# A change to a kernel

A Trainium2 kernel in raw Bass. Each change is traced through the code before it is run; then its result is given, and at the end why.

## The inputs

From the reference program:

~~~python
D_MODEL = 1024
BATCH = 1
SEQ = 2048
DEPTH = 1
D_MIX = D_MODEL
DN_WIDTH = D_MIX // 2
DN_HEADS = 4
DN_HEAD_DIM = DN_WIDTH // DN_HEADS
DN_CONV = 4
DN_CHUNK = 64
CF_WIDTH = D_MIX - DN_WIDTH
CF_KERNEL = 31
IN_COLS = 4 * DN_WIDTH + 2 * DN_HEADS + 2 * CF_WIDTH
N_GROUPS = 8
EXPERTS_PER_GROUP = 8
N_EXPERTS = N_GROUPS * EXPERTS_PER_GROUP
TOP_K = 2
D_EXPERT = D_MODEL // 2
MOE_BLOCK = 128
EPS = 1e-6
N_MOD = 6
kernel_name = "hybrid_deltanet_conformer_hmoe_block"
F32 = jnp.float32
_drawn_inputs = setup_inputs
def setup_inputs(seed: int = 0) -> dict:
    key = jax.random.key(seed)
    ks = jax.random.split(key, 32)
    L, D = DEPTH, D_MODEL
    nrm = lambda k, shape, s: jax.random.normal(k, shape, F32) * s
    gain = lambda k, shape: 1.0 + 0.02 * jax.random.normal(k, shape, F32)
    dt = jnp.exp(jax.random.uniform(ks[7], (L, DN_HEADS), F32) * (math.log(0.1) - math.log(1e-3)) + math.log(1e-3))
    return {
        "x": nrm(ks[0], (BATCH, SEQ, D), 1.0),
        "c": nrm(ks[1], (BATCH, D), 1.0),
        "w_ada": nrm(ks[2], (L, D, N_MOD * D), 0.5 * D ** -0.5),
        "b_ada": nrm(ks[3], (L, N_MOD * D), 0.02),
        "norm_pre_mix": gain(ks[4], (L, D)),
        "norm_post_mix": gain(ks[5], (L, D)),
        "w_in": nrm(ks[6], (L, D, IN_COLS), D ** -0.5),
        "dn_conv_w": nrm(ks[8], (L, DN_CONV, 3 * DN_WIDTH), DN_CONV ** -0.5),
        "dn_a_log": jnp.log(jax.random.uniform(ks[9], (L, DN_HEADS), F32, 1.0, 16.0)),
        "dn_dt_bias": dt + jnp.log(-jnp.expm1(-dt)),
        "dn_norm_w": gain(ks[10], (L, DN_HEAD_DIM)),
        "cf_pw1_b": nrm(ks[11], (L, 2 * CF_WIDTH), 0.02),
        "cf_dw_w": nrm(ks[12], (L, CF_KERNEL, CF_WIDTH), CF_KERNEL ** -0.5),
        "cf_dw_b": nrm(ks[13], (L, CF_WIDTH), 0.02),
        "cf_ln_w": gain(ks[14], (L, CF_WIDTH)),
        "cf_ln_b": nrm(ks[15], (L, CF_WIDTH), 0.02),
        "w_out": nrm(ks[16], (L, D_MIX, D), D_MIX ** -0.5),
        "norm_pre_ffn": gain(ks[17], (L, D)),
        "norm_post_ffn": gain(ks[18], (L, D)),
        "w_router_group": nrm(ks[19], (L, D, N_GROUPS), D ** -0.5),
        "b_router_group": nrm(ks[20], (L, N_GROUPS), 0.01),
        "w_router_expert": nrm(ks[21], (L, D, N_EXPERTS), D ** -0.5),
        "b_router_expert": nrm(ks[22], (L, N_EXPERTS), 0.01),
        "w_gate": nrm(ks[23], (L, N_EXPERTS, D, D_EXPERT), D ** -0.5),
        "w_up": nrm(ks[24], (L, N_EXPERTS, D, D_EXPERT), D ** -0.5),
        "w_down": nrm(ks[25], (L, N_EXPERTS, D_EXPERT, D), D_EXPERT ** -0.5),
    }
def setup_inputs(seed=0):
    import zlib
    import numpy as np
    out = dict(_drawn_inputs(seed))
    spreads = {}
    factors = {'cf_ln_b': 2.693, 'norm_post_ffn': 8.0, 'b_router_expert': 2.887}
    for name, (base, spread) in spreads.items():
        noise = np.random.default_rng([zlib.crc32(name.encode()), seed]).standard_normal(out[name].shape)
        drawn = base * np.exp(spread * noise) if base else spread * noise
        out[name] = __import__('jax').numpy.asarray(drawn.astype(out[name].dtype))
    for name, factor in factors.items():
        out[name] = (out[name] * factor).astype(out[name].dtype)
    return out
~~~

## The kernel

This version passes the check below. Parts that the changes do not touch are left out, as marked.

~~~python
import itertools
from contextlib import ExitStack
import numpy as np
import concourse.bass as bass
from concourse import mybir
from concourse.alu_op_type import AluOpType as ALU
P = 128
SEQ, D = 2048, 1024
NCH = SEQ // P
KD = D // P
HEADS, HD = 4, 128
DNW = HEADS * HD
CFW = D - DNW
# ... lines 14 to 20 left out
NG, EPG = 8, 8
NE = NG * EPG
NR = NG + NE
# ... lines 24 to 26 left out
ROOT_D = float(D) ** 0.5
# ... lines 28 to 39 left out
I_COLS = I_STEP + STEPS + 1
INV = LEVELS - 1
FREED = INV - 1
# ... lines 43 to 48 stand in the diff
FREE_ROW = 1 << 14
BUSY_TABLE, BUSY_FIRST, BUSY_ROWS, BUSY_LAST = 8, 5, 1, 10
SCRATCH = "Internal"
WIN_COLS, WOUT_COLS, LATE_COLS = KD * IN_COLS, KD * D, 2 * QKVG * P + KD * P
# ... lines 53 to 65 left out
C_ID, C_UI, C_US, C_LS, C_ONE, C_LV = 0, 1, 2, 3, 4, 5
C_MATS = 5 + LEVELS
R_ADA, R_NPM, R_NPF = 0, 6 * D, 7 * D
R_DNN = 8 * D
R_ALOG, R_DT, R_RB = R_DNN + HD, R_DNN + HD + HEADS, R_DNN + HD + 2 * HEADS
R_COLS = R_RB + NR
# ... lines 72 to 76 left out
def rows(side):
# ... lines 78 to 89 left out
def over_cols(ap, n):
    return ap.unsqueeze(2).to_broadcast([ap.shape[0], ap.shape[1], n])
def over_heads(ap, n):
    return ap.unsqueeze(1).to_broadcast([ap.shape[0], n, ap.shape[1]])
def build_mixer(nc, t, r, dram):
    sems = []
    with ExitStack() as own:
        def sb(name, shape, dt=F32):
            return own.enter_context(nc.sbuf_tensor(name, shape, dt))
# ... lines 99 to 101 left out
        xin = t.scratch[:, 0:D]
        junk = sb("junk", [P, D], BF16)
        hT = t.scratch[:, D:2 * D].rearrange("p (k c) -> p k c", k=KD)
        pre = t.scratch[:, 2 * D:].rearrange("p (g c) -> p g c", g=QKVG)
# ... lines 106 to 111 left out
        h2n = sb("h2n", [P, D])
        sq = cv[:, 0:HEADS, :]
        x1 = sb("x1", [P, D])
# ... lines 115 to 145 left out
        lgs = sb("lgs", [P, NR])
        adab = sb("ada_bias", [P, 4 * KD])
        cact, selc = sb("c_act", [P, KD]), sb("tile_rows", [P, 1])
        wa = [t.wout[:, 4 * u:4 * u + 4, :].rearrange("p a (b c) -> p (a b) c", c=512) for u in range(2)]
# ... lines 150 to 155 stand in the diff
        pj = [ps("pj0_ps", [P, 4, P]), ps("pj1_ps", [P, 4, P])]
        misc = ps("misc_ps", [P, 512])
# ... lines 158 to 160 left out
        pjf = [bank[:].rearrange("p a b -> p (a b)") for bank in pj]
        wideT = wide[:].rearrange("p (k c) -> p k c", k=KD)
        ada_part, ada_sum = wide[:, 0:512], wide[:, 512:1024]
        e_cn, e_col, e_rows, e_ids = pjf[1][:, 0:NE], pjf[1][0:NE, NE:NE + 1], pjf[1][:, P:P + 2 * NE], pjf[1][0:1, 2 * P:2 * P + 2]
        m_ssq, m_gate = misc[:, 0:8], misc[:, 8:16]
        m_mean, m_lnr, m_lg, m_var = misc[:, 128:256], misc[:, 256:384], misc[:, 384:384 + NR], misc[:, 40:41]
# ... lines 167 to 170 left out
        (cfa_evac, cfb_evac, q_evac, k_evac, v_evac, z_evac) = map(sem, (
            "cfa_evac", "cfb_evac", "q_evac", "k_evac", "v_evac", "z_evac"))
# ... lines 173 to 204 left out
        ONCE = {name: (signal, n + 1) for signal, names in (
            (vector_once, ("bias_cleared", "selc_set", "masks_placed", "masks_set", "adab_set", "params_set", "scale1_0", "scale1_1",
                           "scale2_0", "scale2_1", "router_set", "early_tot", "picked", "first_ready", "h2T_late")),
            (tensor_once, ("adab_ps", "shift_ps", "early_ps", "picked_ps")), (scalar_once, ("c_silu", "decay_exp")))
            for n, name in enumerate(names)}
        wa_in = [sem(f"w_ada_in{n}") for n in range(ADA_FIRST)]
        win_in = [sem(f"w_in_in{n}") for n in range(6)]
        wout_in = [sem("w_out_in0"), sem("w_out_in1")]
        ada_ps, part_read, sum_ps, sum_read, g2_out = map(sem, (
            "ada_ps", "ada_part_read", "ada_sum_ps", "ada_sum_read", "g2_out"))
# ... lines 215 to 226 left out
        ITEMS = ((COL_CFA, 1, cfa_ps, v_evac, 0), (COL_CFB, 0, cfb_ps, z_evac, 0),
                 (0, 1, q_ps, cfa_evac, 1), (DNW, 0, k_ps, cfb_evac, 1), (2 * DNW, 1, v_ps, q_evac, 1))
        def slot_of(n):
            return n if n < ADA_FIRST else n % 2
        block = own.enter_context(nc.Block())
        @block.sync
        def _(sp):
# ... lines 234 to 242 left out
            def stores(i):
# ... lines 244 to 246 left out
                sp.dma_start(chunk(h2d, i), h2n[:]).then_inc(h2n_out, 16)
# ... lines 248 to 251 left out
            def load_ada(n):
                u = slot_of(n)
                if n >= ADA_FIRST:
                    sp.wait_ge(ada_ps, n - 3 if n < ADA_FIRST + 2 else n - 1)
                sp.dma_start(wa[u], dram["w_ada"].rearrange("(k p) n -> p k n", p=P)[
                    :, :, n * 512:(n + 1) * 512]).then_inc(wa_in[u], 16)
# ... lines 258 to 260 left out
            for n in range(ADA_FIRST):
                load_ada(n)
            for n, (first, last) in enumerate(WIN_PARTS):
                if n == 4:
                    load_x(1)
                    sp.wait_ge(ada_ps, 3)
# ... lines 267 to 279 stand in the diff
                stores(i)
            sp.wait_ge(lg_out, 16 * EARLY)
# ... lines 282 to 287 stand in the diff
            stores(NCH - 2)
            load_xr(NCH - 1)
            sp.wait_ge(o_ss, NCH)
# ... lines 291 to 310 stand in the diff
                for k in range(KD):
                    col = k % (P // PT) * PT
                    mm = pe.matmul(ada_part[col:col + PT, :], cact[:, k:k + 1].to_broadcast([P, PT]), wa[u][:, k, :],
                                   start=(k < P // PT), stop=(k >= P // PT and not (biased and col == 0)))
                if biased:
                    pe.wait_ge(bias_in, 16)
                    mm = pe.matmul(ada_part[0:PT, :], ident[:, n:n + 1].to_broadcast([P, PT]), bias, start=False, stop=True)
                mm.then_inc(ada_ps, 1)
            def ada_total(n):
                pe.wait_ge(part_read, n + 1)
                pe.wait_ge(sum_read, n)
                pe.wait_ge(*ONCE["selc_set"])
                pe.wait_ge(*ONCE["adab_set"])
                m, u = n // 2, n % 2
                if m < 2:
                    for k in range(4):
                        mm = pe.matmul(ada_sum[:, k:k + 1], pb[u][:, k * P:(k + 1) * P], selc[:], start=True, stop=True)
                elif m in (3, 4):
                    for k in range(KD):
                        mm = pe.matmul(ada_sum[rows(u), k:k + 1], pb[u].rearrange("p (q k) -> p k q", k=KD)[:, k, :],
                                       selc[:], start=True, stop=True)
                else:
                    mm = pe.matmul(ada_sum, selc[:].to_broadcast([P, P]), pb[u], start=True, stop=True)
                mm.then_inc(sum_ps, 1)
            def front_transposes(j):
                pe.wait_ge(xn_ready, j + 1)
                pe.wait_ge(v_evac, j)
                pe.wait_ge(z_evac, j)
# ... lines 339 to 341 left out
            def project(j, first, last):
                for g in range(first, last):
                    col, bank, written, reader, same = ITEMS[g // 4]
# ... lines 345 to 350 left out
                    for k in range(KD):
                        mm = pe.matmul(pj[bank][:, g % 4, :], t.win[:, k, col + (g % 4) * P:col + (g % 4 + 1) * P],
# ... lines 353 to 355 left out
            def project_z(j, part):
# ... lines 357 to 359 left out
                for k in range(KD):
                    mm = pe.matmul(pjf[part][:, 0:ZH], hT[:, k, :], t.win[:, k, COL_Z + part * ZH:COL_Z + (part + 1) * ZH],
# ... lines 362 to 364 left out
            def decays(j):
# ... lines 366 to 369 left out
                pe.matmul(m_gate[:, 4:8], t.cst[:, C_ONE, :], g4, start=True, stop=True).then_inc(gates_ps, 1)
# ... lines 371 to 393 left out
            def ln_mean(i):
                pe.wait_ge(csum_ready, i + 1)
                pe.wait_ge(ssn_ready, i + 1)
                pe.matmul(m_mean, t.cst[:, C_ONE, :], csum, start=True, stop=True).then_inc(mean_ps, 1)
            def ln_var(i):
                pe.wait_ge(vsum_ready, i + 1)
                pe.matmul(m_var, lnsq[:, 0, :], t.cst[:, C_ONE, 0:1], start=True, stop=True).then_inc(var_ps, 1)
            def ln_spread(i):
                pe.wait_ge(lnd_ready, i + 1)
                pe.matmul(m_lnr, t.cst[:, C_ONE, :], lnd, start=True, stop=True).then_inc(lnr_ps, 1)
# ... lines 404 to 463 left out
            def last_elimination(i):
# ... lines 465 to 468 left out
                for h, half in in_turns(l, l + 1):
                    bank, slot = placed(l, l + 1)[h, half]
                    pe.matmul(b56[rows(half), bank, slot * BK:(slot + 1) * BK], N_of(l, h, half), V_of(l, h, half),
                              start=True, stop=True)
                for h, half in in_turns(l, l + 1):
# ... lines 474 to 476 left out
                    mm = pe.matmul(b56[rows(half), bank, (2 + slot) * BK:(3 + slot) * BK], V_of(l, h, half),
                                   N_of(l, h, half), start=True, stop=True)
                mm.then_inc(el_ps, 1)
            def last_p(i):
                pe.wait_ge(dn_ready, (i + 1) * INV)
                pe.sem_inc(inverse_step, 1)
                for h in range(HEADS):
                    mm = pe.matmul(b56[rows(1), 0, h * BK:(h + 1) * BK], KX[rows(0), h, :],
                                   DN[rows(0), h // 2, (h % 2) * BK:(h % 2 + 1) * BK], start=True, stop=True)
                mm.then_inc(p6_ps, 1)
            def last_n(i):
                pe.wait_ge(p6_ready, i + 1)
                pe.sem_inc(inverse_step, 1)
                for h in range(HEADS):
                    mm = pe.matmul(b56[rows(0), 1, h * BK:(h + 1) * BK], P6[rows(1), h, :], M[rows(1), h, BK:P],
# ... lines 492 to 523 left out
                    pe.matmul(wide[:, half * 512:(half + 1) * 512], mixT[:, k, :],
                              t.wout[:, k, half * 512:(half + 1) * 512], start=(k == HEADS), stop=False)
            def project_out(i, first, last):
# ... lines 527 to 538 stand in the diff
                                       t.wout[:, k, half * 512:(half + 1) * 512], start=(k == HEADS), stop=(k == HEADS - 1))
                if not first:
                    mm.then_inc(mix_ps, 1)
# ... lines 542 to 547 left out
            def router(i, lns, rows_T=mixT):
                pe.wait_ge(h2T_ready, i + 1)
                pe.wait_ge(cfn_ready, lns)
                for k in range(KD):
                    if isinstance(i, int) and i == NCH - 1 and k == KD // 2:
                        pe.wait_ge(*ONCE["h2T_late"])
                    mm = pe.matmul(m_lg, rows_T[:, k, :], t.wr[:, k, :], start=(k == 0), stop=(k == KD - 1))
                mm.then_inc(lg_ps, 1)
            def router_transposes_aside(i):
                pe.wait_ge(x1_ready, i + 1)
                pe.wait_ge(z_evac, NCH)
                hv = x1[:].rearrange("p (q k) -> p k q", k=KD)
                for k in range(KD):
# ... lines 561 to 574 stand in the diff
                j = i + 1
                if not (isinstance(i, int) and i == 0):
                    keys(i)
                ada_turn(i, 7)
                if front:
                    project(j, 0, 4)
                ada_turn(i, 8)
                if front:
                    project(j, 4, 6)
                scores(i)
                if front:
# ... lines 586 to 591 left out
                ada_turn(i, 9)
                queries_on_state(i)
                if front:
                    project(j, 8, 10)
                done = 10
                for l, groups in enumerate(BESIDE):
                    if l < INV - 1:
# ... lines 599 to 606 stand in the diff
                        ln_spread(i)
                    if front:
# ... lines 609 to 615 left out
                if front:
                    project(j, 18, 19)
                last_n(i)
                if front:
                    project(j, 19, 20)
                new_values(i)
                if front:
                    project_z(j, 0)
                state_and_output(i)
                if front:
# ... lines 626 to 631 left out
                if front:
                    decays(j)
            def filled(n, wide_cols=False):
                for _ in range(n):
                    if wide_cols:
# ... lines 637 to 642 stand in the diff
                pe.matmul(e_cn, t.cst[:, C_ONE, :], t.c.tot, start=True, stop=True)
                pe.matmul(e_col, t.c.tot, t.cst[:, C_ONE, 0:1], start=True, stop=True).then_inc(tensor_once, 1)
            def first_rows():
                pe.wait_ge(*ONCE["picked"])
                for n in range(2):
                    pe.matmul(e_rows[:, n * NE:(n + 1) * NE], first_at[0:NE, n:n + 1].to_broadcast([NE, P]),
                              t.cst[0:NE, C_ID, 0:NE], start=True, stop=True)
                pe.wait_ge(early_in, 80)
                pe.matmul(e_ids, t.iop[0:NE, :], first_at[0:NE, :], start=True, stop=True).then_inc(tensor_once, 1)
# ... lines 652 to 672 stand in the diff
                ln_spread(i)
                last_elimination(i)
# ... lines 675 to 687 left out
                filled(4)
# ... lines 689 to 692 left out
            pe.matmul(ada_sum[:, 0:2 * KD], barow, ident[0:2 * KD, 0:2 * KD], start=True, stop=True).then_inc(tensor_once, 1)
# ... lines 694 to 722 left out
        def _(act):
# ... lines 724 to 748 left out
            def front_qkv(j, n, written, evac):
# ... lines 750 to 753 left out
                act.copy(pre[:, 4 * n:4 * n + 4, DNT - 1:], bank[:]).then_inc(evac, 1)
            def front_z(j):
# ... lines 756 to 761 left out
                act.copy(bar, pjf[1][:, DNW - ZH:ZH]).then_inc(z_evac, 1)
# ... lines 763 to 783 left out
            def key_squares(i):
                act.wait_ge(kr_ps, i + 1)
                act.wait_ge(dS_ps, i)
                act.copy(krow[:], b5[:]).then_inc(k_copied, 1)
# ... lines 788 to 805 left out
            def first_evac(i):
                act.wait_ge(d0_ps, i + 1)
                act.copy(DN0[:, :, 0:BK], b5[:, 0:2, :].rearrange("p a (b c) -> p (a b) c", b=2)).then_inc(d0_ready, 1)
            def level_evac(i, l):
                act.wait_ge(el_ps, i * INV + l + 1)
                if l < INV - 1:
                    act.wait_ge(v_ready, i * FREED + l + 1)
                    ins = act.copy(DN[:], b56[:, :, 0:4 * BK])
                else:
                    act.wait_ge(vn_ps, i)
                    act.copy(DN[rows(0), :, 0:2 * BK], b56[rows(0), :, 2 * BK:4 * BK])
                    act.copy(M[rows(0), :, 0:BK].rearrange("p (b s) c -> p b s c", b=2),
                             b56[rows(0), :, 0:2 * BK].rearrange("p b (s c) -> p b s c", s=2))
                    for bank in range(2):
                        ins = act.copy(M[rows(1), 2 * (1 - bank):2 * (2 - bank), BK:P],
                                       b56[rows(1), bank, 0:2 * BK].rearrange("p (s c) -> p s c", s=2))
                ins.then_inc(dn_ready, 1)
            def last_p_evac(i):
                act.wait_ge(p6_ps, i + 1)
                act.wait_ge(n6_ps, i)
                act.activation(P6[rows(1), :, :], b5[rows(1), 0:2, :].rearrange("p a (b c) -> p (a b) c", b=2),
                               ACT.Copy, scale=-1.0).then_inc(p6_ready, 1)
            def last_n_evac(i):
                act.wait_ge(n6_ps, i + 1)
                act.copy(M[rows(0), :, BK:P], b6[rows(0), 0:2, :].rearrange("p a (b c) -> p (a b) c", b=2)).then_inc(m_ready, 1)
            def values_evac(i):
                act.wait_ge(vn_ps, i + 1)
                act.copy(xv[:], b7[:]).then_inc(vn_ready, 1)
            def heads(i):
                act.wait_ge(oT_ps, i + 1)
                act.copy(mixT[:, 0:HEADS, :], b7[:]).then_inc(oT_ready, 1)
# ... lines 837 to 853 left out
            def h2_aside(i, first, last):
                act.wait_ge(h2T_ps, i + 1)
                act.wait_ge(glu_done, NCH)
                act.wait_ge(z_ready, NCH)
                for k in range(first, last):
# ... lines 859 to 872 stand in the diff
                level_evac(i, 5)
                last_p_evac(i)
# ... lines 875 to 884 left out
            def ada_evac(n):
                act.wait_ge(ada_ps, n + 1)
                if n > 1:
                    act.wait_ge(sum_ps, n - 1)
                act.copy(pb[n % 2], ada_part).then_inc(part_read, 1)
            def ada_turn(i, n):
                if isinstance(i, int) and i == 0:
                    ada_evac(n)
            def turn(i, before, front, ahead):
                j = i + 1
                key_squares(i)
                ada_turn(i, 6)
                ada_turn(i, 7)
                ada_turn(i, 8)
# ... lines 899 to 901 left out
                if front:
# ... lines 903 to 905 left out
                ln_square(i)
                ada_turn(i, 9)
# ... lines 908 to 916 stand in the diff
                level_evac(i, 3)
                ln_act(i, 0, 2)
                level_evac(i, 4)
                ln_act(i, 2, CFG)
                if front:
# ... lines 922 to 927 left out
                if front:
                    front_qkv(j, 2, v_ps, v_evac)
                values_evac(i)
                if front:
                    front_z(j)
                if front:
                    front_gates(j)
                heads(i)
                if front:
# ... lines 937 to 939 left out
                if front:
                    front_decays(j)
            def row(a, n):
                return dram["rows"][:, a:a + n].to_broadcast([P, n])
            act.dma_start(barow, dram["rows"][0, R_ADA:R_ADA + 2 * D].rearrange("(k p) -> k p", p=P)).then_inc(rows_in, 16)
            for n in range(2):
                act.dma_start(adab[:, (2 + n) * KD:(3 + n) * KD], dram["rows"][0, R_ADA + (3 + n) * D:R_ADA + (4 + n) * D].rearrange(
# ... lines 947 to 949 left out
            act.dma_start(t.rbias[:], row(R_RB, NR)).then_inc(rows_in, 16)
            act.wait_ge(*ONCE["bias_cleared"])
            act.dma_start(bias[0:ADA, :], dram["rows"][0, R_ADA:R_ADA + 6 * D].rearrange("(n c) -> n c", n=ADA)).then_inc(bias_in, 16)
            act.wait_ge(params_in, 32)
            act.activation(cact[:], t.chp[:, CH_C:CH_C + KD], ACT.Silu).then_inc(scalar_once, 1)
# ... lines 955 to 960 left out
            act.wait_ge(sum_read, 3)
            front_hT(0, 0, KD // 2)
            ada_evac(3)
            act.wait_ge(sum_read, ADA_FIRST)
            front_hT(0, KD // 2, KD)
            act.dma_start(t.G1[:], row(R_NPM, D)).then_inc(late_in, 16)
            act.dma_start(t.wr[:], dram["w_r"]).then_inc(late_in, 16)
            act.wait_ge(*ONCE["params_set"])
            front_glu_a(0)
            front_glu_b(0)
# ... lines 971 to 976 stand in the diff
            ada_evac(4)
            front_gates(0)
            front_hT(1)
# ... lines 980 to 987 stand in the diff
            last_turn(NCH - 1)
        @block.gpsimd
        def _(pool):
# ... lines 991 to 998 left out
            def front_z(j):
                pool.wait_ge(z_evac, j + 1)
# ... lines 1001 to 1055 left out
            def ln_rstd(i):
# ... lines 1057 to 1060 left out
                pool.tensor_tensor(lnd, ident, lnr[:].to_broadcast([P, P]), ALU.mult).then_inc(lnd_ready, 1)
# ... lines 1062 to 1081 left out
            pool.wait_ge(*ONCE["masks_set"])
# ... lines 1083 to 1116 left out
            pool.wait_ge(*ONCE["params_set"])
# ... lines 1118 to 1127 left out
        def _(dve):
# ... lines 1129 to 1145 left out
            def cf_rounds(j, first, last):
                for r in range(first, last):
                    if r == 0:
                        dve.wait_ge(glu_done, j + 1)
                        dve.wait_ge(mean_ps, j)
                        dve.wait_ge(xc_ready, j)
                    else:
                        dve.wait_ge(cf_tap, j * CFT + r)
                    for g in range(CFG):
                        w = t.chp[:, CH_CFW + g * CFT + r:CH_CFW + g * CFT + r + 1]
                        src = cfpre[:, g, r:r + P]
                        if r == 0:
                            ins = dve.tensor_scalar(cvf[:, g, :], src, w, t.chp[:, CH_DWB + g:CH_DWB + g + 1],
                                                    ALU.mult, ALU.add)
                        else:
                            ins = dve.scalar_tensor_tensor(cvf[:, g, :], src, w, cvf[:, g, :], ALU.mult, ALU.add)
                    ins.then_inc(cf_tap, 1)
# ... lines 1163 to 1180 left out
            def front_ba(j):
                dve.wait_ge(z_evac, j + 1)
# ... lines 1183 to 1220 left out
            def scores(i):
# ... lines 1222 to 1227 left out
                dve.tensor_tensor(KD_[rows(1), :, :], b5[rows(1), :, BK:P], EU[rows(1), :, BK:P],
# ... lines 1229 to 1245 left out
            def level_v(i, l):
                dve.wait_ge(el_ps, i * INV + l)
                dve.tensor_tensor(V[:].rearrange("p (b s) c -> p b s c", b=2),
                                  b56[:, :, 4 * BK:6 * BK].rearrange("p b (s c) -> p b s c", s=2),
                                  t.cst[:, C_LV + l, 0:BK].unsqueeze(1).unsqueeze(1).to_broadcast([P, 2, 2, BK]),
# ... lines 1251 to 1270 left out
            def post_scaled(i):
                dve.wait_ge(mix_ss, i + 1)
                dve.wait_ge(h2n_out, 16 * i)
                dve.tensor_tensor(h2n[:], wide[:], t.G1[:], ALU.mult).then_inc(mix_normed, 1)
            def post_added(i):
# ... lines 1276 to 1278 left out
                dve.scalar_tensor_tensor(x1[:], h2n[:], rs1, x1[:], ALU.mult, ALU.add).then_inc(x1_ready, 1)
# ... lines 1280 to 1282 left out
            def h2(i, rstd=rs2):
                dve.wait_ge(x1_rstd, i + 1)
                dve.wait_ge(x1_ready, i + 1)
# ... lines 1286 to 1292 stand in the diff
                dve.wait_ge(lg_ps, i + 1)
                dve.wait_ge(lg_out, 16 * i)
# ... lines 1295 to 1306 left out
            def ada_read(n):
                dve.wait_ge(sum_ps, n + 1)
                m, u = n // 2, n % 2
                half, r = slice(4 * u, 4 * u + 4), rows(u)
                if m == 0:
                    ins = dve.tensor_tensor(t.B1[:, half], ada_sum[:, 0:4], adab[:, half], ALU.add)
                elif m == 1:
                    dve.tensor_tensor(t.A1[:, half], ada_sum[:, 0:4], adab[:, KD + 4 * u:KD + 4 * u + 4], ALU.add).then_inc(vector_once, 1)
                    dve.wait_ge(*ONCE[f"scale1_{u}"])
                    ins = dve.scalar_tensor_tensor(t.A1[:, half], t.A1[:, half], 1.0,
                                                   t.chp[:, CH_NPRE + 4 * u:CH_NPRE + 4 * u + 4], ALU.add, ALU.mult)
                elif m == 2:
                    dve.wait_ge(late_in, 32)
                    part = t.G1[:, 512 * u:512 * u + 512]
# ... lines 1321 to 1334 stand in the diff
                    ada_read(n)
            def turn(i, before, front, ahead):
                j = i + 1
                keys(i)
                ada_turn(i, 6)
                if front:
# ... lines 1341 to 1344 left out
                cf_rounds(i, FIRST_LATE if isinstance(i, int) and i == 0 else LATE, CFT)
                ada_turn(i, 7)
                if front:
# ... lines 1348 to 1352 left out
                if front:
                    front_glu(j)
                state_values(i)
                ada_turn(i, 8)
                state_output(i)
                if front:
# ... lines 1359 to 1376 stand in the diff
                    dn_conv(j, 0, q_evac)
                    dn_conv(j, 1, k_evac)
                if not ahead:
                    cf_rounds(j, 16, 19)
                new_state(i)
                output(i)
                if front:
                    dn_conv(j, 2, v_evac)
                gate(i)
                if front:
                    front_ba(j)
                    cf_rounds(j, 16 if ahead else 19, 21 if ahead else 24)
                    front_g(j)
                    cf_rounds(j, 21 if ahead else 24, LATE if ahead else LAST_LATE)
            def pick_first():
                dve.wait_ge(*ONCE["early_ps"])
# ... lines 1393 to 1398 left out
            def place_first():
                dve.wait_ge(*ONCE["picked_ps"])
                dve.wait_ge(*ONCE["picked"])
# ... lines 1402 to 1411 left out
            def last_turn(i):
                keys(i)
                scaled_values(i)
                cf_rounds(i, LAST_LATE, CFT)
# ... lines 1416 to 1445 left out
            ROUNDS = (1, 5, 8, 12, 14, 16)
            dve.memset(bias, 0.0).then_inc(vector_once, 1)
            dve.wait_ge(params_in, 32)
            dve.tensor_reduce(selc[:], ident[:, 0:P:PT], AXX, ALU.add).then_inc(vector_once, 1)
            for l in range(INV):
                dve.tensor_copy(t.cst[rows(1), C_LV + l, 0:BK], t.cst[rows(1), C_LV + l, BK:P])
            dve.tensor_copy(strict[rows(0), :], t.cst[rows(0), C_US, 0:BK])
            dve.tensor_copy(strict[rows(1), :], t.cst[rows(1), C_US, BK:P])
            dve.tensor_copy(t.cst[rows(0), C_LV + LEVELS - 1, 0:BK], t.cst[rows(0), C_ID, 0:BK])
            dve.tensor_copy(t.cst[rows(1), C_LV + LEVELS - 1, 0:BK], t.cst[rows(1), C_ID, BK:P]).then_inc(vector_once, 1)
            dve.wait_ge(*ONCE["masks_placed"])
# ... lines 1457 to 1461 left out
            dve.wait_ge(*ONCE["adab_ps"])
            dve.tensor_copy(adab[:, 0:2 * KD], ada_sum[:, 0:2 * KD]).then_inc(vector_once, 1)
            dve.wait_ge(*ONCE["adab_set"])
# ... lines 1465 to 1469 left out
            dve.wait_ge(*ONCE["decay_exp"])
            dve.tensor_scalar(t.nega[:], t.gaterow[:, 0:HEADS], -1.0, None, ALU.mult).then_inc(vector_once, 1)
            for n in range(1, ADA_FIRST):
                ada_read(n)
            dve.wait_ge(*ONCE["params_set"])
# ... lines 1475 to 1478 left out
            cf_rounds(0, 0, 5)
            dn_conv(0, 0, q_evac)
            cf_rounds(0, 5, 7)
            dn_conv(0, 1, k_evac)
            front_xn(1)
            cf_rounds(0, 7, 8)
            dn_conv(0, 2, v_evac)
            cf_rounds(0, 8, 10)
            front_ba(0)
            cf_rounds(0, 10, 13)
            front_g(0)
            ada_read(4)
            cf_rounds(0, 13, 16)
            ada_read(5)
# ... lines 1493 to 1499 stand in the diff
            last_turn(NCH - 1)
    nc.clear_and_free_semaphores(sems)
# ... lines 1502 to 1516 left out
def routing_programs(r, t, dram):
# ... lines 1518 to 1585 left out
    def route_gpsimd(pool):
# ... lines 1587 to 1612 left out
        pool.tensor_copy(rankers[:, 1, :], t.cst[:, C_ONE, :]).then_inc(rankers_set, 1)
# ... lines 1614 to 1639 left out
    def route_tensor(pe):
# ... lines 1641 to 1644 left out
        pe.matmul(ccol, tot, t.cst[:, C_ONE, 0:1], start=True, stop=True).then_inc(rank_ps, 1)
# ... lines 1646 to 1659 left out
        pe.matmul(basr, t.cst[0:NE, C_ONE, :], diag[0:NE, :], start=True, stop=True).then_inc(base_ps, 1)
# ... lines 1661 to 1795 left out
def build_experts_and_combine(nc, r, t, dram):
    with ExitStack() as own:
        def sb(name, shape, dt=F32):
            return own.enter_context(nc.sbuf_tensor(name, shape, dt))
# ... lines 1800 to 1853 left out
        def _(sp):
# ... lines 1855 to 1891 left out
            sp.dma_start(G2[:], dram["g2"].to_broadcast([P, D])).then_inc(g2_in, 16)
            sp.dma_start(npf, dram["rows"][:, R_NPF:R_NPF + D].to_broadcast([P, D])).then_inc(g2_in, 16)
# ... lines 1894 to 1905 left out
        def _(pool):
# ... lines 1907 to 1933 left out
            pool.memset(hp2[:, 1:2], D * EPS).then_inc(hp_set, 1)
# ... lines 1935 to 2024 left out
        def _(act):
# ... lines 2026 to 2041 left out
            def hid_evac(s):
                act.wait_ge(hidT_done, s + 1)
                act.wait_ge(y1_done, s)
                for k in range(0, KE, 2):
                    act.copy(hT[:, k:k + 2, :], hp[:, k:k + 2, :]).then_inc(hidT_ready, 1)
# ... lines 2047 to 2158 left out
def choose_group(dve, then, c, at, shifted=None):
    n = at.stop - at.start
    G = c.lg[:, at, 0:NG]
    E = c.lg[:, at, NG:NR].rearrange("p t (g e) -> p t g e", g=NG)
    then(dve.tensor_reduce(c.gm[:, at], G, AXX, ALU.max))
    ins = dve.tensor_tensor(c.ge[:, at], G, over_cols(c.gm[:, at], NG), ALU.subtract)
# ... lines 2165 to 2167 left out
    then(dve.tensor_tensor(c.W[:, at].rearrange("p t e g -> p t g e"), E,
                           c.ohg[:, at].unsqueeze(3).to_broadcast([P, n, NG, EPG]), ALU.mult))
    then(dve.tensor_reduce(c.sel[:, at], c.W[:, at], AXX, ALU.add))
def choose_experts(dve, then, c, at, gap_ready=None):
# ... lines 2172 to 2177 left out
    ins = dve.tensor_tensor(c.ew[:, at], c.m2[:, at], c.m1[:, at], ALU.subtract)
# ... lines 2179 to 2181 left out
    then(dve.tensor_tensor(c.W[:, at], c.ohg[:, at].unsqueeze(3).to_broadcast([P, n, NG, EPG]),
                           c.sel2[:, at].unsqueeze(2).to_broadcast([P, n, NG, EPG]), ALU.mult))
def build(nc, dram):
    with ExitStack() as ctx:
        def sb(where, name, shape, dt=F32):
            return where.enter_context(nc.sbuf_tensor(name, shape, dt))
        t, r = Tiles(), Tiles()
        t.ctx, t.nc = ctx, nc
        t.cst = sb(ctx, "cst", [P, C_MATS, P])
        t.A2, t.B2 = sb(ctx, "A2", [P, KD]), sb(ctx, "B2", [P, KD])
        t.scratch = sb(ctx, "scratch", [P, 2 * D + QKVG * (DNT - 1 + P)])
        t.c = choice_tiles(t.scratch)
        t.home = sb(ctx, "home", [P, WIN_COLS + WOUT_COLS + LATE_COLS])
# ... lines 2195 to 2199 left out
        slots = t.home[:, SLOT:3 * SLOT].rearrange("p (v c) -> p v c", v=2)
        r.longgu = [t.home[:, 0:2 * KD * DE].rearrange("p (k f) -> p k f", f=DE)]
        r.longdn = [t.home[:, 2 * KD * DE:SLOT].rearrange("p (k f) -> p k f", f=D)]
        r.shortgu = slots[:, :, 0:2 * KD * DE].rearrange("p v (k f) -> p v k f", f=DE)
        r.shortdn = slots[:, :, 2 * KD * DE:].rearrange("p v (k f) -> p v k f", f=D)
        with ExitStack() as mix:
            t.A1, t.B1 = sb(mix, "A1", [P, KD]), sb(mix, "B1", [P, KD])
            t.chp = sb(mix, "chp", [P, CH_COLS])
            t.G1 = sb(mix, "G1", [P, D])
            t.dnn = sb(mix, "dnn", [P, HD])
# ... lines 2210 to 2217 stand in the diff
            build_mixer(nc, t, r, dram)
        r.ids, r.tok, r.wts = t.c.ids.bitcast(U32), t.c.tok.bitcast(U32), t.c.wts
# ... lines 2220 to 2223 left out
        with ExitStack() as wts:
            r.xg, r.gcol = sb(wts, "xg", [P, D]), sb(wts, "gather_rows", [P, 1], U32)
            r.slot1, r.G2 = sb(wts, "long1", [P, SLOT]), sb(wts, "G2", [P, D])
            r.longgu.append(r.slot1[:, 0:2 * KD * DE].rearrange("p (k f) -> p k f", f=DE))
            r.longdn.append(r.slot1[:, 2 * KD * DE:SLOT].rearrange("p (k f) -> p k f", f=D))
# ... lines 2229 to 2233 left out
    cst = np.stack(mats, axis=1).astype(np.float32)
# ... lines 2235 to 2243 left out
def kernel(**inputs):
# ... lines 2245 to 2255 left out
    rows = np.concatenate([a[n][0].reshape(-1) for n in (
        "b_ada", "norm_post_mix", "norm_post_ffn", "dn_norm_w", "dn_a_log", "dn_dt_bias",
        "b_router_group", "b_router_expert")])[None, :]
    w_r = np.concatenate([a["w_router_group"][0], a["w_router_expert"][0]], axis=1).reshape(P, KD, NR)
    feeds = {"x": a["x"][0], "chp": chp, "rows": rows, "w_ada": a["w_ada"][0], "w_in": cols(a["w_in"][0]),
# ... lines 2261 to 2264 left out
    arrays, dram = {}, {}
# ... lines 2266 to 2268 left out
        dram[n] = nc.dram_tensor(f"in_{n}_dram", v.shape, mybir.dt.from_np(v.dtype), kind="ExternalInput").ap()
    for n, shape, dt in (("x1", (SEQ, D), F32), ("h2", (SEQ, D), F32), ("y", (2 * SEQ, D), F32),
                         ("lg", (NCH, P, NR), F32), ("g2", (1, D), F32), ("table", (P * (STEPS + 2), 1), U32)):
        dram[n] = nc.dram_tensor(f"{n}_dram", shape, dt, kind=SCRATCH).ap()
    dram["out"] = nc.dram_tensor("out_0_dram", (1, SEQ, D), F32, kind="ExternalOutput").ap()
# ... lines 2274 to 2276 left out
~~~

## The check

Each version is built for the chip and then run in the instruction-level simulator with its race detector on. The run must end, and the outputs must be finite and agree with the reference within bounds. A version can fail by a data race, a semaphore race, a deadlock, NaN or inf, wrong values, a read of memory that it has not written, or a refusal by the build. The simulator fills memory that was never written with NaN and refuses most reads of bytes that still belong to an earlier tile. The race detector takes semaphore waits and drains, with what follows from them, as order. Queue order serves between TensorE's matmuls and transposes, except in the row-tile case below; on another engine it does not order a compute instruction's write after an earlier compute instruction's read, whatever the distance. It also counts as data races, when nothing orders them, two engines on one PSUM bank and 32-partition quadrant, reads included; two matmuls from different row tiles of one tiling mode into one bank and quadrant; and two Pool instructions in which different Q7 cores both read or both write the same 16 partitions, the cores being counted from each operand's start partition. A wait on an engine's compute instruction covers its earlier compute instructions. Most reads of SBUF or PSUM bytes last written under another tensor's name are refused, padding included.

## Change 1, to the kernel above

~~~diff
--- before.py
+++ after.py
@@ -43,6 +43,7 @@
 EARLY = NCH - 2
 ADA = 6 * D // 512
 ADA_FIRST = 4
+ADA_EARLY = ADA - 2
 PT = 32
 RANK_BITS, STEP_BITS, WIDTH_BITS = 11, 7, 2
 AT_STEP, AT_WIDTH, AT_ROW = 1 << RANK_BITS, 1 << (RANK_BITS + STEP_BITS), 1 << (RANK_BITS + STEP_BITS + WIDTH_BITS)
@@ -150,6 +151,8 @@
         wa += [t.win[:, :, 2 * DNW:3 * DNW], t.win[:, :, COL_Z:COL_Z + DNW]]
         pb = [h2n[:, 512 * u:512 * u + 512] for u in range(2)]
         bias, barow = x1[:, 0:512], x1[0:2 * KD, 512:512 + P]
+        wg = [t.home[:, KD * 512 * u:KD * 512 * (u + 1)].rearrange("p (k c) -> p k c", k=KD) for u in range(2)]
+        pg, bg, g2row = (t.home[:, 2 * KD * 512 + D * n:2 * KD * 512 + D * (n + 1)] for n in range(3))
         def ps(name, shape):
             return own.enter_context(nc.psum_tensor(name, shape, F32))
         wide = ps("wide_ps", [P, D])
@@ -267,13 +270,11 @@
                 if n == 5:
                     sp.wait_ge(ada_ps, 4)
                 sp.dma_start(t.win[:, :, first:last], dram["w_in"][:, :, first:last]).then_inc(win_in[n], 16)
-            for n in range(ADA_FIRST, ADA):
+            for n in range(ADA_FIRST, ADA_EARLY):
                 load_ada(n)
             for u in range(2):
-                sp.wait_ge(ada_ps, ADA - 1 + u)
+                sp.wait_ge(ada_ps, ADA_EARLY - 1 + u)
                 sp.dma_start(t.wout[:, 4 * u:4 * u + 4, :], dram["w_out"][:, 4 * u:4 * u + 4, :]).then_inc(wout_in[u], 16)
-            sp.wait_ge(sum_read, ADA)
-            sp.dma_start(dram["g2"], h2n[0:1, :]).then_inc(g2_out, 16)
             with sp.Fori(0, NCH - 2) as i:
                 load_x(i + 2)
                 load_xr(i)
@@ -282,6 +283,11 @@
             sp.wait_ge(xnT_ps, NCH)
             sp.wait_ge(z_ps, NCH)
             sp.dma_start(t.c.lg[:, 0:EARLY, :], dram["lg"][0:EARLY].rearrange("t p e -> p t e")).then_inc(early_in, 16)
+            for u in range(2):
+                n = ADA_EARLY + u
+                sp.dma_start(wg[u], dram["w_ada"].rearrange("(k p) n -> p k n", p=P)[
+                    :, :, n * 512:(n + 1) * 512]).then_inc(wa_in[2], 16)
+            sp.dma_start(bg[0:1, :], dram["rows"][:, R_ADA + ADA_EARLY * 512:R_ADA + ADA * 512]).then_inc(wa_in[2], 16)
             sp.wait_ge(dn_tap, 12 * NCH)
             sp.dma_start(t.c.io8, dram["io8"]).then_inc(early_in, 16)
             load_xr(NCH - 2)
@@ -291,20 +297,22 @@
             sp.dma_start(t.rkc, dram["rkc"]).then_inc(early_in, 16)
             sp.dma_start(t.iop, dram["iop"]).then_inc(early_in, 16)
             sp.dma_start(t.ids0, dram["ids"]).then_inc(early_in, 16)
+            sp.wait_ge(sum_read, ADA)
+            sp.dma_start(dram["g2"], g2row[0:1, :]).then_inc(g2_out, 16)
             stores(NCH - 1)
+            sp.wait_ge(g2_out, 16)
             sp.wait_ge(*ONCE["first_ready"])
             long = sp.value_load(r.first[0:1, 0:1], min_val=0, max_val=NE - 1)
             short = sp.value_load(r.first[0:1, 1:2], min_val=0, max_val=NE - 1)
             for m in range(3):
                 load_long(sp, r, dram, m, long, 0)
                 load_short(sp, r, dram, m, short, 0)
-            sp.wait_ge(g2_out, 16)
             sp.wait_ge(x1_out, 16 * NCH)
             sp.wait_ge(h2n_out, 16 * NCH)
         @block.tensor
         def _(pe):
             def ada(n):
-                u, biased = slot_of(n), n // 2 in (2, 5)
+                u, biased = slot_of(n), n // 2 == 2
                 pe.wait_ge(wa_in[u], 16 if n < ADA_FIRST else 16 * (n // 2))
                 pe.wait_ge(*ONCE["c_silu"])
                 pe.wait_ge(part_read, n)
@@ -527,12 +535,12 @@
                 if first:
                     pe.wait_ge(cf_ready, i + 1)
                     pe.wait_ge(h2T_ready, i)
+                    pe.wait_ge(*ONCE["router_set"])
                 else:
                     pe.wait_ge(oT_ready, i + 1)
                 if isinstance(i, int) and i == 0:
                     pe.wait_ge(wout_in[1 if first else 0], 16)
-                    pe.wait_ge(sum_read, ADA)
-                    pe.wait_ge(*ONCE["router_set"])
+                    pe.wait_ge(sum_read, ADA_EARLY)
                 for half in range(2):
                     for k in range(first, last):
                         mm = pe.matmul(wide[:, half * 512:(half + 1) * 512], mixT[:, k, :],
@@ -561,14 +569,14 @@
                     mm = pe.transpose(pj[k // 4][:, k % 4, :], hv[:, k, :], ident)
                 mm.then_inc(h2T_ps, 1)
             def shift_logits():
-                pe.wait_ge(sum_read, ADA)
+                pe.wait_ge(sum_read, ADA_EARLY)
                 for k in range(KD):
                     mm = pe.matmul(ada_sum[:, 0:NR], t.B2[:, k:k + 1].to_broadcast([P, P]), t.wr[:, k, :], start=(k == 0), stop=(k == KD - 1))
                 mm.then_inc(tensor_once, 1)
             def ada_turn(i, n):
                 if isinstance(i, int) and i == 0:
                     ada_total(n - 1)
-                    if n < ADA:
+                    if n < ADA_EARLY:
                         ada(n)
             BESIDE = (2, 2, 1, 1, 1, 1)
             def turn(i, before, front, ahead):
@@ -599,8 +607,8 @@
                         eliminate(i, l)
                     else:
                         last_elimination(i)
-                    if l < 3:
-                        ada_turn(i, 10 + l)
+                    if l == 0:
+                        ada_turn(i, 10)
                     if l == 1:
                         ln_var(i)
                     if l == 2:
@@ -637,6 +645,19 @@
                         pe.matmul(pjf[0], ident, t.cst[:, C_UI:C_UI + 4, :], start=True, stop=True)
                     else:
                         pe.matmul(pj[0][:, 0, :], ident, t.cst[:, C_UI, :], start=True, stop=True)
+            def gate2_parts(u):
+                pe.wait_ge(wa_in[2], 16 + 3 * 16)
+                pe.wait_ge(z_evac, NCH)
+                for k in range(KD):
+                    col = k % (P // PT) * PT
+                    mm = pe.matmul(pjf[u][col:col + PT, :], cact[:, k:k + 1].to_broadcast([P, PT]), wg[u][:, k, :],
+                                   start=(k < P // PT), stop=(k >= P // PT))
+                mm.then_inc(ada_ps, 1)
+            def gate2_total(u):
+                pe.wait_ge(part_read, ADA_EARLY + u + 1)
+                pe.matmul(pjf[u][0:1, :], selc[:], pg[:, 512 * u:512 * (u + 1)], start=True, stop=False)
+                pe.matmul(pjf[u][0:1, :], t.cst[0:1, C_ONE, 0:1], bg[0:1, 512 * u:512 * (u + 1)], start=False,
+                          stop=True).then_inc(sum_ps, 1)
             def early_counts():
                 pe.wait_ge(*ONCE["early_tot"])
                 pe.wait_ge(h2T_ready, NCH - 1)
@@ -652,21 +673,20 @@
             def last_turn(i):
                 keys(i)
                 scores(i)
+                gate2_parts(0)
                 queries_on_state(i)
-                pe.wait_ge(z_evac, NCH)
-                filled(10)
+                gate2_parts(1)
                 keys_on_state(i)
                 first_transposes(i)
-                filled(3)
                 eliminate(i, 0)
                 ln_mean(i)
-                filled(3)
+                gate2_total(0)
                 eliminate(i, 1)
-                filled(3)
+                gate2_total(1)
                 eliminate(i, 2)
-                filled(3)
                 eliminate(i, 3)
                 ln_var(i)
+                pe.wait_ge(sum_read, ADA)
                 filled(3)
                 eliminate(i, 4)
                 filled(2)
@@ -859,14 +879,24 @@
                     ins = act.activation(glut_zn[:, k, :], pj[k // 4][:, k % 4, :], ACT.Identity, scale=t.A2d[:, k:k + 1])
                 if last == KD:
                     ins.then_inc(h2T_ready, 1)
+            def gate2_evac(u):
+                act.wait_ge(ada_ps, ADA_EARLY + u + 1)
+                act.copy(pg[:, 512 * u:512 * (u + 1)], pjf[u]).then_inc(part_read, 1)
+            def gate2_kept(u):
+                act.wait_ge(sum_ps, ADA_EARLY + u + 1)
+                act.copy(g2row[0:1, 512 * u:512 * (u + 1)], pjf[u][0:1, :]).then_inc(sum_read, 1)
             def last_turn(i):
                 key_squares(i)
                 mix_squares(i - 1)
+                gate2_evac(0)
+                gate2_evac(1)
                 first_evac(i)
                 level_evac(i, 0)
                 level_evac(i, 1)
                 ln_square(i)
+                gate2_kept(0)
                 level_evac(i, 2)
+                gate2_kept(1)
                 x1_squares(i - 1)
                 level_evac(i, 3)
                 level_evac(i, 4)
@@ -908,9 +938,7 @@
                 level_evac(i, 0)
                 if before:
                     h2(i - 1)
-                ada_turn(i, 10)
                 level_evac(i, 1)
-                ada_turn(i, 11)
                 if front:
                     front_qkv(j, 0, q_ps, q_evac)
                 level_evac(i, 2)
@@ -971,6 +999,7 @@
             front_qkv(0, 0, q_ps, q_evac)
             front_qkv(0, 1, k_ps, k_evac)
             front_ss(1)
+            act.wait_ge(*ONCE["router_set"])
             front_qkv(0, 2, v_ps, v_evac)
             qkv(0)
             front_z(0)
@@ -980,8 +1009,7 @@
             ada_evac(5)
             front_decays(0)
             turn(0, False, True, True)
-            act.wait_ge(sum_read, ADA)
-            act.wait_ge(*ONCE["router_set"])
+            act.wait_ge(sum_read, ADA_EARLY)
             with act.Fori(1, NCH - 2) as i:
                 turn(i, True, True, True)
             turn(NCH - 2, True, True, False)
@@ -1286,7 +1314,7 @@
                 dve.tensor_scalar(h2n[:], x1[:], rstd, ROOT_D, ALU.mult, ALU.mult).then_inc(h2n_ready, 1)
             def router_parts():
                 dve.wait_ge(*ONCE["shift_ps"])
-                dve.wait_ge(sum_read, ADA)
+                dve.wait_ge(sum_read, ADA_EARLY)
                 dve.tensor_scalar(t.A2d[:], t.A2[:], ROOT_D, None, ALU.mult)
                 dve.tensor_tensor(t.rbias[:], t.rbias[:], ada_sum[:, 0:NR], ALU.add).then_inc(vector_once, 1)
             def logits(i):
@@ -1321,14 +1349,12 @@
                     ins = dve.scalar_tensor_tensor(part, part, ROOT_D, ada_sum, ALU.mult, ALU.mult)
                 elif m == 3:
                     ins = dve.tensor_tensor(t.B2[r, :], ada_sum[r, 0:KD], adab[r, 2 * KD:3 * KD], ALU.add)
-                elif m == 4:
+                else:
                     dve.tensor_tensor(t.A2[r, :], ada_sum[r, 0:KD], adab[r, 3 * KD:4 * KD],
                                       ALU.add).then_inc(vector_once, 1)
                     dve.wait_ge(*ONCE[f"scale2_{u}"])
                     ins = dve.scalar_tensor_tensor(t.A2[r, :], t.A2[r, :], 1.0, t.chp[r, CH_NFFN:CH_NFFN + KD],
                                                    ALU.add, ALU.mult)
-                else:
-                    ins = dve.tensor_copy(pb[u][0:1, :], ada_sum[0:1, :])
                 ins.then_inc(sum_read, 1)
             def ada_turn(i, n):
                 if isinstance(i, int) and i == 0:
@@ -1359,18 +1385,18 @@
                     cf_rounds(j, 0, 1)
                 for l in range(1, INV):
                     level_v(i, l)
-                    if l < 4:
-                        ada_turn(i, 8 + l)
+                    if l == 1:
+                        ada_turn(i, 9)
                     if l == 2:
                         ln_eps(i)
                     if l == 3:
                         ln_scale(i)
                     if l == 4 and before:
                         logits(i - 1)
+                    if front:
+                        cf_rounds(j, ROUNDS[l - 1], ROUNDS[l])
                     if l == 5 and isinstance(i, int) and i == 0:
                         router_parts()
-                    if front:
-                        cf_rounds(j, ROUNDS[l - 1], ROUNDS[l])
                 if ahead:
                     front_xn(i + 2)
                 if front:
@@ -1493,7 +1519,6 @@
             cf_rounds(0, 16, FIRST_LATE)
             turn(0, False, True, True)
             dve.wait_ge(*ONCE["router_set"])
-            dve.wait_ge(g2_out, 16)
             with dve.Fori(1, NCH - 2) as i:
                 turn(i, True, True, True)
             turn(NCH - 2, True, True, False)
@@ -2210,8 +2235,8 @@
             t.gaterow, t.babias = sb(mix, "gaterow", [P, 2 * HEADS]), sb(mix, "babias", [P, 2 * HEADS])
             t.nega, t.halfb = sb(mix, "nega", [P, HEADS]), sb(mix, "halfb", [P, 2 * CFG])
             t.rbias = sb(mix, "rbias", [P, NR])
+            t.wr = sb(mix, "wr", [P, KD, NR])
             t.A2d = sb(mix, "A2_root_d", [P, KD])
-            t.wr = sb(mix, "wr", [P, KD, NR])
             t.win = t.home[:, 0:WIN_COLS].rearrange("p (k c) -> p k c", k=KD)
             t.wout = t.home[:, WIN_COLS:WIN_COLS + WOUT_COLS].rearrange("p (k c) -> p k c", k=KD)
             t.late = t.home[:, WIN_COLS + WOUT_COLS:].rearrange("p (g c) -> p g c", c=P)
~~~

### Trace

1. The hunks, in order.
 - Constants: ADA_EARLY = ADA - 2 = 10, with ADA = 6*1024/512 = 12.
 - Views of t.home: wg[0], wg[1] at columns 0:4096 and 4096:8192, pg at 8192:9216, bg at 9216:10240, g2row at 10240:11264.
 - SP: load_ada now stops at n = 9, w_out loads wait ada_ps 9 and 10, the early g2 store goes; three late DMAs on wa_in[2]; g2 store late from g2row; g2_out wait ahead of the expert loads.
 - PE: `biased` only for m == 2; project_out waits router_set in its `first` branch and sum_read 10; shift_logits waits sum_read 10; ada_turn stops at 10; gate2_parts and gate2_total in banks pj0, pj1; last_turn fills reduced.
 - ACT: gate2_evac, gate2_kept; turns 10 and 11 dropped; a router_set wait put in the prologue before `front_qkv(0, 2, v_ps, v_evac)`, and the one after turn(0) removed.
 - DVE: router_parts waits sum_read 10, moved after cf_rounds; m == 5 branch dropped; ada_turn only at l == 1; g2_out wait dropped.
 - build: t.wr allocated before t.A2d.

2. Counts of the ada chain. PE ada_turn runs n = 7..10: ada_total(6)..ada_total(9), ada(7)..ada(9). With the prologue, ada_ps reaches 10. ACT evacuates 6..9 in turn(0), giving part_read 10. DVE reads 6, 7, 8 and then `ada_turn(i, 9)`, giving sum_read 10. The w_out halves reuse wa[0] and wa[1]; the last users are n = 8 (ada_ps 9) and n = 9 (ada_ps 10), matching `ADA_EARLY - 1 + u`. These counts agree.

3. Late loads. Does wg land on weights still in use? The region lies in t.win (24640 columns). SP has waited `z_ps, NCH` before the three DMAs, and a wait on PE's last projection covers PE's earlier ones. wa_in[2] holds 16 from n = 2 and gains 48, so `16 + 3 * 16` = 64 demands all three in full, as the Trainium skill's DMA page requires of DMAs sharing a semaphore. Every byte of bg[0:1] read by PE is written: the source is [1, 1024].

4. Banks of gate2. gate2_parts waits `z_evac, NCH`, so ACT's reads of pj0 and pj1 are over. ACT's evac follows ada_ps 11 and 12; gate2_total(u) follows part_read 11 + u; gate2_kept follows sum_ps 11 + u; the next `filled(3)` follows sum_read 12. The four column tiles each start their own quadrant at k < 4. The bias matmul has K = 1 after a K = 128 matmul, hence a different tiling mode, and adds onto the same element in issue order (the PSUM page of the Trainium skill has matmul writes land in issue order). No collision appears here.

5. Reuse by the expert loads. load_long writes home from column 0; SP has first waited sum_read 12 and `g2_out, 16`, so wg, pg, bg and g2row are finished with.

6. Last-turn cycle? ACT waits ada_ps 11 and 12 before first_evac; PE issues both parts before first_transposes. gate2_total(1) precedes eliminate(2), and ACT's gate2_kept(1) follows level_evac 2, which needs eliminate(2). PE's `pe.wait_ge(sum_read, ADA)` comes after eliminate(3). The order is consistent from the printed lines; queries_on_state is left out.

7. The moved ACT wait. What value does `act.wait_ge(*ONCE["router_set"])` need? In the vector_once list, bias_cleared is 1, selc_set 2, masks_placed 3, masks_set 4, adab_set 5, params_set 6, scale1_0 and scale1_1 7 and 8, scale2_0 and scale2_1 9 and 10, router_set 11. So vector_once must reach 11.

8. Who supplies 9, 10 and 11? scale2_u comes from ada_read(8) and ada_read(9), called by DVE in turn(0) (`ada_turn(i, 8)` and the l == 1 call). 11 comes from router_parts, called only under `if l == 5 and isinstance(i, int) and i == 0`, also in DVE's turn(0). No prologue line on DVE gives more than 8: bias, selc, masks two, adab, params, then scale1_0 and scale1_1 from ada_read(2) and ada_read(3).

9. Can DVE reach turn(0) while ACT stands at that wait? DVE's prologue runs `dn_conv(0, 0, q_evac)`, `dn_conv(0, 1, k_evac)`, front_xn(1), then `dn_conv(0, 2, v_evac)`. v_evac is incremented by ACT in `front_qkv(0, 2, v_ps, v_evac)`, the instruction just behind the new wait. The wait inside dn_conv is left out, but the semaphore is its argument, so it may be tested independently. DVE next does front_ba(0), whose printed line is `dve.wait_ge(z_evac, j + 1)`, that is z_evac 1. z_evac is incremented by ACT's front_z(0), also behind the wait. So DVE stops at front_ba(0) at the latest, with vector_once 8.

10. Is there another way round? ada_read(4) and ada_read(5) come after front_ba(0) and so does turn(0). ada_read(8) moreover needs ada_ps 9, whose PE work waits for part_read from ACT's ada_evac(4) and later, again behind the wait. No other engine is printed as incrementing vector_once; ONCE ties the names to DVE's signal. Queues are in order, so ACT cannot slip past.

11. The moved waits elsewhere. In project_out, start is at k == HEADS, so the branch with `first` nonzero is issued first and protects wide from DVE's read of ada_sum. That placement would have been sound; it never gets there.

12. Weighing. Steps 2 to 6 show the gate move consistent in counts, banks and reuse. Step 9 shows a cycle certain on every schedule: ACT waits for vector_once 11, DVE waits for z_evac 1 (or v_evac 1) from ACT. The forecast is a deadlock in the prologue, before any value is produced.

Verdict before the run: it deadlocks (chance of passing: 2 in 100).

### Result

The version deadlocked.

~~~text
DeadlockException: Deadlock detected!
simulate(): machine quiescent with 49 timeline(s) still parked — deadlock:
  core 0 I-2335: parked on SemWait { wait: SyncWait { sync_type: semaphore, id: 231, ant_name: Some("vector_once"), wait_mode: sem_ge_imm, wait_value: Some(11), wait_reg: None }, receive_overhead_ns: 4 }
  core 0 I-2884: parked on SemWait { wait: SyncWait { sync_type: semaphore, id: 137, ant_name: Some("g_ready"), wait_mode: sem_ge_imm, wait_value: Some(1), wait_reg: None }, receive_overhead_ns: 8 }
  core 0 I-3302: parked on SemWait { wait: SyncWait { sync_type: semaphore, id: 123, ant_name: Some("v_evac"), wait_mode: sem_ge_imm, wait_value: Some(1), wait_reg: None }, receive_overhead_ns: 7 }
[cut]
~~~

## Trying a fix

Steps 7 to 10 found it: I-2335 is ACT's moved wait, `vector_once` at 11; I-3302 waits for `v_evac` 1, which sits behind it. I-2884 waits for `g_ready` 1, likely downstream; the message is cut. The wait belongs after ACT's `turn(0, False, True, True)`, before `h2`.

~~~diff
--- before.py
+++ after.py
@@ -1000,5 +1000,4 @@
             front_qkv(0, 1, k_ps, k_evac)
             front_ss(1)
-            act.wait_ge(*ONCE["router_set"])
             front_qkv(0, 2, v_ps, v_evac)
             qkv(0)
@@ -1011,4 +1010,5 @@
             turn(0, False, True, True)
             act.wait_ge(sum_read, ADA_EARLY)
+            act.wait_ge(*ONCE["router_set"])
             with act.Fori(1, NCH - 2) as i:
                 turn(i, True, True, True)
~~~

ACT can now give `v_evac` 1 and `z_evac` 1, so DVE reaches turn(0), where `router_parts` brings `vector_once` to 11. ACT's wait then stands behind all of its turn(0) work and ahead of its later uses of the router values. The main risk is a fault the deadlock hid, in the late gate matmuls, the left-out position of `shift_logits`, or reuse of `t.home`. The printed counts and bank waits agree, so passing is likely. Chance of passing: 87 in 100.

The patched version passed the check.

The run confirms that moving the wait behind `turn(0, False, True, True)` removes the deadlock and that no further fault shows in the simulator; the patched version was not run on a chip. The patch cures the fault and takes back only the misplaced move, so the late gate computation stays. The two hunks were tested together only. The retained `sum_read` wait asks for nothing new, since `router_parts` itself waits for `ADA_EARLY`. "Likely downstream" for `g_ready` is a guess at left-out lines.

## Why change 1 failed

A wait can be met only by an increment that does not itself need an instruction queued behind that wait. The rule comes from the code, with in-order queues from the Trainium skill's page on TensorE, where ScalarE and VectorE are strict FIFO. Before the change, ACT made this wait only after `turn(0, ...)`, with everything that DVE needed already issued.

A chip would hang as well (not run): the skill's page on debugging hangs lists unsatisfiable semaphore waits among the causes.

The trace in hindsight. The forecast of a deadlock was right. Steps 7 to 9 decided it, and they hold.

Step 12 is false in "before any value is produced": DVE's `ada_read(1)` to `ada_read(3)` need nothing behind the new wait, so values in `t.B1` and `t.A1` are already written when the engines stop.

Step 9 rested in part on `dn_conv`'s left-out wait, but the printed `front_ba` line carries the argument. Step 6's `queries_on_state` is also left out. The patched version keeps the gate move of steps 2 to 6 and the `project_out` wait of step 11, so the check accepts both.

To carry over. When a change moves a wait earlier on one in-order engine, count what the signalling engine can have given by then, and check whether its remaining increments need an instruction queued behind the moved wait.
